# A change to a kernel

A Trainium2 kernel in raw Bass. Each change is traced through the code before it is run; then its result is given, and at the end why.

## The inputs

From the reference program:

~~~python
D_MODEL = 1024
BATCH = 1
SEQ = 512
DEPTH = 2
DEC_BATCH = 1
DEC_SEQ = 32
PAST_LEN = 512
CHUNK = 64
EPS = 1e-6
N_AB = (DEPTH + 1) // 2
N_C = DEPTH // 2
H_A = D_MODEL // 256
DK_A = 128
DV_A = 128
CONV_W = 4
A_QK = H_A * DK_A
A_V = H_A * DV_A
CONV_DIM = 2 * A_QK + A_V
H_B = D_MODEL // 256
HD_B = 128
B_W = H_B * HD_B
FOX_QBLK = 128
HQ_C = D_MODEL // 64
HKV_C = HQ_C // 4
G_C = HQ_C // HKV_C
HD_C = 64
WINDOW = 128
NB_C = WINDOW // CHUNK
H_X = 4
HD_X = 128
MEM_LEN = 256
D_FF = 4 * D_MODEL
AB_IN = CONV_DIM + A_V + 2 * H_A + 3 * B_W + H_B
AB_MIX = A_V + B_W
C_IN = (HQ_C + 2 * HKV_C) * HD_C
C_MIX = HQ_C * HD_C
kernel_name = 'hybrid_stream_gdn_fox_swa_step'
~~~

The reference program's inputs, by name, type and shape:

~~~text
x_prompt: float32 [1, 512, 1024]
mem_prompt: float32 [1, 256, 1024]
x_sample: float32 [1, 32, 1024]
state_gdn: float32 [1, 1, 4, 128, 128]
state_gdn_conv: float32 [1, 1, 3, 1536]
cache_fox_k: float32 [1, 1, 512, 4, 128]
cache_fox_v: float32 [1, 1, 512, 4, 128]
cache_fox_logf: float32 [1, 1, 512, 4]
cache_swa_k: float32 [1, 1, 128, 4, 64]
cache_swa_v: float32 [1, 1, 128, 4, 64]
cache_mem_k: float32 [2, 1, 256, 4, 128]
cache_mem_v: float32 [2, 1, 256, 4, 128]
g_mix: float32 [2, 1024]
w_in_ab: float32 [1, 1024, 3596]
conv_w_a: float32 [1, 4, 1536]
a_log_a: float32 [1, 4]
dt_bias_a: float32 [1, 4]
onorm_g_a: float32 [1, 128]
f_bias_b: float32 [1, 4]
w_out_ab: float32 [1, 1024, 1024]
w_in_c: float32 [1, 1024, 1536]
sinks_c: float32 [1, 16]
w_out_c: float32 [1, 1024, 1024]
g_mem: float32 [2, 1024]
w_xkv: float32 [2, 1024, 1024]
g_cross: float32 [2, 1024]
w_xq: float32 [2, 1024, 512]
w_xo: float32 [2, 512, 1024]
g_mlp: float32 [2, 1024]
w_up: float32 [2, 1024, 4096]
w_down: float32 [2, 4096, 1024]
g_final: float32 [1024]
~~~

## The kernel

This version passes the check below. Parts that the changes do not touch are left out, as marked.

~~~python
import concourse.bass as bass
from concourse import mybir
from contextlib import ExitStack
def build_program(nc, t):
    f32, f32r = mybir.dt.float32, mybir.dt.float32r
    ALU, ACT, AX = mybir.AluOpType, mybir.ActivationFunctionType, mybir.AxisListType
    D = t["x_prompt"].shape[2]
    NPT = t["x_prompt"].shape[1]
    NS = t["x_sample"].shape[1]
    N = NPT + NS
    HALF = N // 2
    KT = D // 128
    H = t["state_gdn"].shape[2]
    HD = 128
    NCONV = t["state_gdn_conv"].shape[3] // 128
    CW = t["conv_w_a"].shape[1]
    PAD = CW - 1
    CH = 64
    PAST = t["cache_fox_k"].shape[2]
# ... lines 20 to 24 left out
    NB = DFF // D
    TT = NPT // 128
    NTOK = TT + 1
    EPS = 1e-6
    BIG = 1e30
    TOK = [(j, 128 * j, 128) for j in range(TT)] + [(TT, NPT, NS)]
    UPAD = PAD + NPT + PAD + NS
    GATES = 3 * H
    LIN = {}
# ... lines 34 to 40 left out
    DRAINED = {}
    for name, panels, tpp in order:
        LIN[name] = (p, q, panels, tpp)
        DRAINED[name] = d
        p, q, d = p + panels, q + panels * tpp, d + panels * tpp // (2 if name[:3] == "mlp" else 1)
    PANELS = p
    def last_tile(name):
        return DRAINED[name] + LIN[name][2] * LIN[name][3]
# ... lines 49 to 55 left out
    with ctx:
        def sem(name):
            return ctx.enter_context(nc.semaphore(name))
        cursor = [(nc.sbuf_base + 31) // 32 * 32]
        def place(name, shape, dt=f32, at=None):
            size = 4
            for n in shape[1:]:
                size *= n
            size = (size + 31) // 32 * 32
            if at is None:
                at = cursor[0]
                cursor[0] += size
            return nc.alloc_sbuf_tensor_at(name, shape, dt, offset=at)
        x = place("x", [128, KT, N])
        xh_at = cursor[0]
        xh = place("xh", [128, KT, N], f32r)
        xl_at = cursor[0]
# ... lines 73 to 76 left out
        rstd = place("rstd", [128, N])
        acc_at = cursor[0]
        acc = place("acc", [128, N])
        sq_at = cursor[0]
        sq = place("sq", [128, 2, N])
        probs = place("probs", [128, 3, N], at=acc_at)
        ident = place("ident", [128, 128])
        ones = place("ones", [128, 128])
# ... lines 85 to 98 left out
        eps_col = place("eps_col", [128, 1])
# ... lines 100 to 107 left out
        ARENA = cursor[0]
        peak = [ARENA]
        def arena(*parts):
            out, at = [], ARENA
            for part in parts:
# ... lines 113 to 115 left out
                size = 4
# ... lines 117 to 123 left out
        (ua, z, vb_f, kb_f, qb_f, vb_n, nF, PT0) = arena(
            ("ua", [128, NCONV, UPAD]), ("z", [128, H, N]),
            ("vb_f", [128, H, N]), ("kb_f", [128, H, N]), ("qb_f", [128, H, N]),
            ("vb_n", [128, NTOK, H * HD]), ("nF", [128, H, N]),
            ("PT0", [128, 2, 5 * 128]))
        gates_at = peak[0] - 4 * 2 * 5 * 128
        size = 4 * KT * GATES
# ... lines 131 to 143 stand in the diff
            tt_ = place(name, shape, dt, at=after_gates[0])
            size = 4
# ... lines 146 to 153 left out
        peak[0] = max(peak[0], after_gates[0])
        gat = [ka_at]
        def gbuf(name, shape):
            b = place(name, shape, f32, at=gat[0])
            size = 4
# ... lines 159 to 166 left out
        AT, um, wT, qe, kd = [gbuf(n, [128, 2, H, 128]) for n in ("AT", "um", "wT", "qe", "kd")]
        S = gbuf("S", [128, 3, H, 128])
# ... lines 169 to 176 stand in the diff
            ("kc_rows", [128, HKV * HDC]), ("vc_rows", [128, HKV * HDC]), ("kcT", [128, 2, WIN]),
            ("PTC", [128, 2, 5 * 128]))
# ... lines 179 to 188 left out
        LP = ctx.enter_context(nc.psum_tensor("LP", [128, 4, 512], f32))
        MP = ctx.enter_context(nc.psum_tensor("MP", [128, 4, 512], f32))
# ... lines 191 to 200 left out
        product_done = sem("product_done")
        drained = sem("drained")
        x_loaded, par_loaded, mask_done = sem("x_loaded"), sem("par_loaded"), sem("mask_done")
        param_turned, param_ready = sem("param_turned"), sem("param_ready")
        x_turned, x_done = sem("x_turned"), sem("x_done")
        sq_ready, sq_used, xh_ready, xs_ready = sem("sq_ready"), sem("sq_used"), sem("xh_ready"), sem("xs_ready")
        stat_done, rstd_ready = sem("stat_done"), sem("rstd_ready")
        act_step, dve_step, pe_step = sem("act_step"), sem("dve_step"), sem("pe_step")
        stored = sem("stored")
# ... lines 210 to 216 stand in the diff
                                                           sem("oh_ready"), sem("ol_ready"))
        inv_pe, inv_act, inv_dve = [[sem(f"inv_{e}{half}") for half in range(2)] for e in ("pe", "act", "dve")]
        rec_pe, rec_act, rec_dve = sem("rec_pe"), sem("rec_act"), sem("rec_dve")
        row_pe, row_act, row_dve = sem("row_pe"), sem("row_act"), sem("row_dve")
        s_loaded = sem("s_loaded")
        mem_loaded, mem_act, mem_dve, mem_pe = sem("mem_loaded"), sem("mem_act"), sem("mem_dve"), sem("mem_pe")
        cx_loaded, cx_pe, cx_act = sem("cx_loaded"), sem("cx_pe"), sem("cx_act")
        cc_loaded, cc_pe, cc_act = sem("cc_loaded"), sem("cc_pe"), sem("cc_act")
        y_pe, y_act, y_dve = sem("y_pe"), sem("y_act"), sem("y_dve")
        arena_free = sem("arena_free")
        rows_pe, rows_act = sem("rows_pe"), sem("rows_act")
        head_sq, head_sum, head_ln, head_exp, head_mul = (sem("head_sq"), sem("head_sum"), sem("head_ln"),
# ... lines 229 to 235 stand in the diff
            GROUP[name] = (len(UNITS), len(units))
            UNITS.extend(units)
# ... lines 238 to 306 left out
        def delta_order(j):
# ... lines 308 to 321 left out
                if i >= 2 and (i - 2) % 4 == 0 or not main:
                    out, rec = out + rec[:1], rec[1:]
# ... lines 324 to 329 stand in the diff
                w, c0 = {"in_a": (t["w_in_ab"][0], 0), "in_b": (t["w_in_ab"][0], 16 * 128 + 2 * H),
                         "in_c": (t["w_in_c"][0], 0), "mem": (t["w_xkv"][l], 0), "xq": (t["w_xq"][l], 0),
                         "out": (t["w_out_ab"][0] if l == 0 else t["w_out_c"][0], 0)}[
                             name if name in ("in_a", "in_b", "in_c") else name[:-1]]
                v = w.rearrange("(k p) n -> p k n", p=128)
                return lambda i: v[:, :, bass.ds(c0 + 256 * i, 256)]
            v = t["w_xo"][l].rearrange("(k p) n -> p k n", p=128)
            return lambda i: v[:, :, bass.ds(512 * i, 512)]
        @block.sync
        def _(sp):
# ... lines 340 to 342 left out
            row = 0
# ... lines 344 to 357 left out
            def load(slot, source, kt, panel):
                if not (isinstance(panel, int) and panel < 2):
                    sp.wait_ge(w_lo, panel - 1)
                sp.dma_start(stage[slot][:, :].rearrange("p (k n) -> p k n", k=kt), source
                             ).then_inc(w_loaded[slot], 16)
# ... lines 363 to 366 left out
            def rest(name, kt=KT):
                p0, _, panels, _ = LIN[name]
                src = loads_of(name)
                if panels > 2:
                    with sp.Fori(1, panels // 2) as i:
                        load(0, src(2 * i), kt, p0 + 2 * i)
                        load(1, src(2 * i + 1), kt, p0 + 2 * i + 1)
            def product(name, kt=KT):
                first_pair(name, kt)
                rest(name, kt)
            def mlp(l):
                p0 = LIN[f"mlp{l}"][0]
# ... lines 379 to 400 left out
            sp.wait_ge(x_done, KT)
            w = t["w_in_ab"][0].rearrange("(k p) n -> p k n", p=128)
            sp.dma_start(w_gate[:, :, 0:2 * H], w[:, :, 16 * 128:16 * 128 + 2 * H]).then_inc(gate_in, 16)
            sp.dma_start(w_gate[:, :, 2 * H:3 * H], w[:, :, w.shape[2] - H:w.shape[2]]).then_inc(gate_in, 16)
# ... lines 405 to 423 stand in the diff
            sp.wait_ge(drained, DRAINED["in_c"] + 4)
            sp.dma_start(kc_rows[:, :], t["cache_swa_k"][0, 0].rearrange("p h d -> p (h d)")).then_inc(cc_loaded, 16)
            sp.dma_start(vc_rows[:, :], t["cache_swa_v"][0, 0].rearrange("p h d -> p (h d)")).then_inc(cc_loaded, 16)
            layer_end(1)
            sp.wait_ge(stored, 16 * STORES_TOTAL)
        @block.gpsimd
        def _(pool):
            n = [0]
            def step(inst):
                inst.then_inc(mask_done, 1)
                n[0] += 1
                pool.wait_ge(mask_done, n[0])
# ... lines 436 to 477 left out
        def _(pe):
# ... lines 479 to 490 left out
            TOKENS = ((0, HALF), (HALF, N))
            def pair(free, Pn, tpp, kt, halves, X, ready, after_first=None):
                for s in range(2):
                    pe.wait_ge(w_lo, Pn + s + 1)
                    for i in range(tpp):
                        tt_ = s * tpp + i
                        if free(tt_) is not None:
                            pe.wait_ge(*free(tt_))
                        tile(tt_ % 2, s, 128 * i, None, kt, halves, X, ready if tt_ == 0 else None
# ... lines 500 to 513 stand in the diff
                    if n:
                        pe.wait_ge(rstd_ready, n)
                    for half, (a, b) in enumerate(TOKENS):
                        mm = pe.matmul(MP[:, half, 0:HALF], ones[:, :], acc[:, a:b], start=True, stop=True)
# ... lines 518 to 524 stand in the diff
                    if u >= 2:
                        pe.wait_ge(ex_ready if UNITS[u - 2]["kind"] == "cross" else nm_ready, u - 1)
                    for g in range(U["G"]):
                        at = g * U["nk"]
# ... lines 529 to 533 left out
                def turn(u):
                    U = UNITS[u]
                    P, G_ = U["P"], U["G"]
# ... lines 537 to 539 left out
                    for g in range(G_):
                        at = g * U["nk"]
# ... lines 542 to 547 left out
                def values(u):
                    U = UNITS[u]
# ... lines 550 to 554 left out
                    for g in range(1 if shared else G_):
                        w = (G_ if shared else 1) * P
                        for c, (n, v) in enumerate(U["v"]):
                            at = (c * G_ + g) * P
# ... lines 559 to 562 left out
                for i in range(-1, count + 3):
                    if 2 <= i < count + 2:
                        turn(u0 + i - 2)
                    if i >= 3:
# ... lines 567 to 572 stand in the diff
            pe.transpose(MP[:, 1, 0:PAD * NCONV], conv_rows[:, :], ident[0:PAD * NCONV, 0:PAD * NCONV]
                         ).then_inc(param_turned, 1)
            pe.wait_ge(x_loaded, 16 * NTOK)
            for k in range(KT):
                if k >= 2:
                    pe.wait_ge(x_done, k - 1)
                for j, a, P in TOK:
                    mm = pe.transpose(LP[:, 2 * (k % 2) + j // TT, (a % NPT):(a % NPT) + P],
                                      x_rows[0:P, j, 128 * k:128 * k + 128], ident[0:P, 0:P])
# ... lines 582 to 621 stand in the diff
                    pe.wait_ge(ol_ready, GROUP["fox_p"][0] + GROUP["fox_p"][1])
                    pe.wait_ge(gate_in, 16 * 3)
                    pe.wait_ge(vpast_in, 16)
                for h in range(H):
# ... lines 626 to 629 left out
                    for j in range(nt):
# ... lines 631 to 636 left out
                        if j < TT:
                            mm = pe.matmul(LP[:, b, 128 * j:512], lf.to_broadcast([P, 128]),
                                           upper[0:P, 0:512 - 128 * j], start=(j == 0),
                                           stop=(j == TT - 1), skip_group_check=True)
                        if sample:
                            m = (ones[:, 0:NS] if j < TT else upper[0:NS, 0:NS])
# ... lines 643 to 670 stand in the diff
                nch = 2 if P == 128 else 1
# ... lines 672 to 686 left out
            def inverse(half, name, j):
                _, a, P = TOK[j]
# ... lines 689 to 772 left out
            for j in range(NTOK + 1):
                for what in delta_order(j):
# ... lines 775 to 777 left out
                        recurrence(what[1], j - 1)
# ... lines 779 to 785 stand in the diff
                for k in range(KT):
# ... lines 787 to 860 left out
        def _(act):
            n = [0]
            def step(inst):
                inst.then_inc(act_step, 1)
                n[0] += 1
            def settled():
                act.wait_ge(act_step, n[0])
            def store(dst, src):
                act.dma_start(dst, src).then_inc(stored, 16)
                STORES[0] += 1
            def split(s, need):
                act.wait_ge(w_loaded[s], need)
                act.copy(wh[s][:, :], stage[s][:, :]).then_inc(w_hi, 1)
# ... lines 874 to 877 left out
            def product(name):
                p0, t0, panels, tpp = LIN[name]
                with act.Fori(0, panels // 2) as i:
                    splits(p0, t0, tpp, i)
            def norm(n_, last=False):
                g = n_
                for k in range(KT):
# ... lines 885 to 888 left out
                    if not last:
                        act.activation(xh[:, k, :], x[:, k, :], ACT.Copy, scale=gain(g, k)).then_inc(xh_ready, 1)
            def make_rstd(n_, squared=False):
                act.wait_ge(stat_done, n_ + 1)
                src = MP[:, 0:2, 0:HALF]
                dst = rstd[:, :].rearrange("p (a n) -> p a n", a=2)
                step(act.activation(dst, src, ACT.Ln, bias=eps_col[:, :], scale=1.0 / D))
                settled()
                if squared:
# ... lines 898 to 904 stand in the diff
                    P, nk, s = U["P"], U["nk"], u % 2
                    act.wait_ge(nm_ready, u + 1)
                    for g in range(U["G"]):
                        at = slice(g * nk, (g + 1) * nk)
                        cross = U["kind"] == "cross"
                        inst = act.activation(probs[0:P, u % 3, at], LP[0:P, 2 * s, at] if cross else probs[0:P, u % 3, at],
                                              ACT.Exp, bias=nm[0:P, s, g:g + 1], scale=U["scale"] if cross else 1.0,
                                              accum_out=rs[0:P, s, g:g + 1])
                    if U["kind"] == "swa":
                        inst = act.activation(es[0:P, s, :], es[0:P, s, :], ACT.Exp)
                    inst.then_inc(ex_ready, 1)
                def pt(u):
                    U = UNITS[u]
                    s, w = u % 2, U["P"] * U["G"]
                    act.wait_ge(tr_ready, u + 1)
                    if u >= 2:
                        act.wait_ge(o_ready, u - 1)
                    full = sum(n_ == 128 for n_, _ in U["v"])
                    inst = act.copy(U["PT"][:, s, 0:full * w], MP[:, s, 0:full * w])
                    if full < len(U["v"]):
                        rows = U["v"][-1][0]
                        inst = act.copy(U["PT"][0:rows, s, full * w:full * w + w], MP[0:rows, s, full * w:full * w + w])
                    inst.then_inc(pt_ready, 1)
                def high(u):
                    U = UNITS[u]
                    act.wait_ge(o_ready, u + 1)
                    act.copy(U["hi"], out_bank(U, u)).then_inc(oh_ready, 1)
                for i in range(count + 3):
                    if 2 <= i < count + 2:
                        pt(u0 + i - 2)
                    if i < count:
# ... lines 936 to 941 stand in the diff
            act.wait_ge(param_ready, 1)
            norm(0)
            split(0, 16)
            split(1, 16)
            make_rstd(0)
# ... lines 947 to 953 stand in the diff
            act.wait_ge(gate_dve, 4)
            act.activation(Gb[:, :, :], Gb[:, :, :], ACT.Exp).then_inc(gate_act, 1)
            act.activation(gate_par[:, 0, :], gate_par[:, 0, :], ACT.Exp).then_inc(gate_act, 1)
            act.wait_ge(gate_act, 5)
            act.activation(Gb[:, :, :], Gb[:, :, :], ACT.Ln, bias=one_col[:, :]).then_inc(gate_act, 1)
            act.wait_ge(gate_dve, GATE_LOGF)
            act.activation(Gb[:, :, 0:H], Gb[:, :, 0:H], ACT.Exp, scale=-1.0).then_inc(gate_act, 1)
# ... lines 961 to 982 stand in the diff
                    b = 2 * (h % 2)
                    inst = act.activation(nF[:, h, 0:512], LP[:, b, 0:512], ACT.Copy, scale=-1.0)
# ... lines 985 to 1028 stand in the diff
                _, a, P = TOK[j]
                nch, par = (2 if P == 128 else 1), j % 2
                act.wait_ge(row_pe, j + 1)
                act.activation(qe[:, par, :, 0:P], MP[:, 0, 0:H * P].rearrange("p (h n) -> p h n", h=H), ACT.Exp)
# ... lines 1033 to 1036 left out
            def inverse(half, name, j):
                _, a, P = TOK[j]
# ... lines 1039 to 1045 left out
                if name == "gram":
                    act.wait_ge(row_act, j + 1)
                    for i in range(2):
                        inst = act.activation(dec[0:P, h0 + i, 0:P], LP[0:P, b0, i * P:i * P + P], ACT.Exp,
                                              bias=gsm[0:P, par, h0 + i:h0 + i + 1])
                elif name == "turns":
                    act.copy(kn[0:P, hs, :], two_heads(b0, 0, 128))
                    for i in range(2):
                        act.activation(vbt[0:P, h0 + i, :], LP[0:P, b0, 256 + 128 * i:384 + 128 * i], ACT.Copy,
                                       scale=Gb[0:P, j, h0 + i:h0 + i + 1])
# ... lines 1056 to 1181 left out
        def _(dve):
            n = [0]
            def step(inst):
                inst.then_inc(dve_step, 1)
                n[0] += 1
                return n[0]
# ... lines 1188 to 1206 left out
            def banks(T):
                s = T % 2
                return LP[:, 2 * s:2 * s + 2, 0:HALF]
            def two(v):
                return v.rearrange("p (a n) -> p a n", a=2)
            def residual_product(name):
                _, t0, panels, tpp = LIN[name]
                with dve.Fori(0, KT // 4) as i:
                    for m in range(4):
                        dve.wait_ge(product_done, t0 + 4 * i + m + 1)
                        dst = x[:, bass.ds(4 * i + m, 1), :].rearrange("p o (a n) -> p (o a) n", a=2)
# ... lines 1218 to 1224 stand in the diff
                    P, nk, s, G_, kind = U["P"], U["nk"], u % 2, U["G"], U["kind"]
                    buf = probs[0:P, u % 3, 0:G_ * nk]
# ... lines 1227 to 1235 left out
                        dve.tensor_scalar(nm[0:P, s, :], nm[0:P, s, :], U["scale"], None, ALU.mult
                                          ).then_inc(nm_ready, 1)
# ... lines 1238 to 1265 left out
                def normed(u):
                    U = UNITS[u]
# ... lines 1268 to 1280 left out
                def low(u):
                    U = UNITS[u]
# ... lines 1283 to 1285 left out
                for i in range(count + 4):
                    turns = ([scored(u0 + i)] if i < count else []) + ([normed(u0 + i - 1)] if 1 <= i <= count else [])
                    while turns:
# ... lines 1289 to 1294 stand in the diff
            step(dve.tensor_scalar(neg_sinks[:, :], sinks[:, :], -1.0, None, ALU.mult))
            for m, w in ((dist_p, 256), (dist_s, WIN + NS)):
# ... lines 1297 to 1309 left out
            dve.tensor_copy(ua[:, :, PAD + NPT:PAD + NPT + PAD].rearrange("p f i -> p i f"),
                            MP[:, 1, 0:PAD * NCONV].rearrange("p (i f) -> p i f", i=PAD)).then_inc(param_ready, 1)
            norm(0)
            dve.wait_ge(gate_act, 1)
            dve.tensor_tensor(wgl[:, :, :], w_gate[:, :, :], wgh[:, :, :].bitcast(f32), ALU.subtract
# ... lines 1315 to 1321 stand in the diff
                    row = ua[:, bass.ds(4 * i + m, 1), :].rearrange("p o n -> p (o n)")
                    dve.tensor_tensor(row[:, PAD:PAD + HALF], LP[:, b, 0:HALF], rstd[:, 0:HALF], ALU.mult)
                    dve.tensor_tensor(row[:, PAD + HALF:PAD + NPT], LP[:, b + 1, 0:NPT - HALF], rstd[:, HALF:NPT],
# ... lines 1325 to 1341 stand in the diff
                return gate_par[:, i:i + 1, :].to_broadcast([128, NTOK, H])
            step(dve.tensor_tensor(G[:, :, H:2 * H], G[:, :, H:2 * H], bc(1), ALU.add))
# ... lines 1344 to 1353 left out
            dve.wait_ge(gate_act, 6)
# ... lines 1355 to 1357 left out
            step(dve.tensor_tensor(Gb[:, :, H:2 * H], Ga[:, :, H:2 * H], bc(0), ALU.mult))
# ... lines 1359 to 1370 stand in the diff
                for i in range(CW):
                    if i == 0:
                        dve.tensor_scalar(b, ua[:, f, 0:NPT], conv_w(0, f), None, ALU.mult)
                        inst = dve.tensor_scalar(e, ua[:, f, PAD + NPT:PAD + NPT + NS], conv_w(0, f), None, ALU.mult)
                    else:
                        dve.wait_ge(conv_dve, 2 + CW * f + i)
                        dve.scalar_tensor_tensor(out=b, in0=ua[:, f, i:i + NPT], scalar=conv_w(i, f), in1=b,
                                                 op0=ALU.mult, op1=ALU.add)
# ... lines 1379 to 1389 stand in the diff
                _, a, P = TOK[j]
# ... lines 1391 to 1395 left out
            def inverse(half, name, j):
                _, a, P = TOK[j]
# ... lines 1398 to 1561 left out
def kernel(**inputs):
# ... lines 1563 to 1573 left out
    _, np_, d = s["x_prompt"]
    ns = s["x_sample"][1]
    _, _, h, dk, dv = s["state_gdn"]
    cw, cdim = s["state_gdn_conv"][2:]
    win, hkv, hdc = s["cache_swa_k"][2:]
    depth, _, mem, hx, hdx = s["cache_mem_k"]
# ... lines 1580 to 1587 left out
    for name, shape in outs:
        t[f"o_{name}"] = nc.dram_tensor(f"o_{name}", shape, _mybir.dt.float32, kind="ExternalOutput").ap()
# ... lines 1590 to 1592 left out
~~~

## The check

Each version is built for the chip and then run in the instruction-level simulator with its race detector on. The run must end, and the outputs must be finite and agree with the reference within bounds. A version can fail by a data race, a semaphore race, a deadlock, NaN or inf, wrong values, a read of memory that it has not written, or a refusal by the build. The simulator fills memory that was never written with NaN and refuses most reads of bytes that still belong to an earlier tile.

## Change 1, to the kernel above

~~~diff
--- before.py
+++ after.py
@@ -131,13 +131,18 @@
         w_gate = place("w_gate", [128, KT, GATES], at=gates_at)
         wgh = place("wgh", [128, KT, GATES], f32r, at=gates_at + size)
         wgl = place("wgl", [128, KT, GATES], f32r, at=gates_at + 2 * size)
-        k_out = place("k_out", [128, 2, H * HD], at=sq_at)
+        k_out = place("k_out", [128, TT, H * HD], at=peak[0] - 4 * (2 * 5 * 128 + H * N))
+        conv_new = place("conv_new", [128, 2, PAD, NCONV], at=gates_at + 3 * size)
+        conv_newT = place("conv_newT", [2 * NCONV * PAD, 128], at=gates_at + 3 * size + 512)
         gT = place("gT", [GATES, N], at=acc_at)
         at = ARENA + 4 * (NCONV * UPAD + H * N)
         at = (at + 31) // 32 * 32
         ka_at = at
         kpT = place("kpT", [128, H, PAST], at=xh_at)
+        kp_rows = place("kp_rows", [128, PAST // 128, H * HD], at=xh_at + 4 * H * PAST)
         vp_n = place("vp_n", [128, PAST // 128, H * HD], at=xl_at)
+        k_out_s = place("k_out_s", [NS, H * HD], at=peak[0])
+        head_squares = place("head_squares", [128, N], at=peak[0] + 4 * H * HD)
         gates_start = peak[0] + 4 * 2 * N
         after_gates = [gates_start]
         def more(name, shape, dt=f32):
@@ -169,8 +174,6 @@
         gsm = gbuf("gsm", [128, 2, 16])
         eg = gbuf("eg", [128, 2, 2, H])
         assert gat[0] <= gates_start
-        conv_new = place("conv_new", [128, 2, PAD, NCONV], at=xl_at)
-        conv_newT = place("conv_newT", [2 * NCONV * PAD, 128], at=xl_at + 1024)
         (q_c, k_c, v_c, v_cn, kc_out, kc_rows, vc_rows, kcT, PTC) = arena(
             ("q_c", [128, 8, N]), ("k_c", [128, 2, N]), ("v_c", [128, 2, N]),
             ("v_cn", [128, NTOK, HKV * HDC]), ("kc_out", [128, 2, HKV * HDC]),
@@ -210,7 +213,7 @@
         relu_ready, hh_ready, hsq_ready, h_ready, down_mul = (sem("relu_ready"), sem("hh_ready"),
                                                               sem("hsq_ready"), sem("h_ready"), sem("down_mul"))
         gate_pe, gate_act, gate_dve = sem("gate_pe"), sem("gate_act"), sem("gate_dve")
-        conv_act, conv_dve, conv_pe = sem("conv_act"), sem("conv_dve"), sem("conv_pe")
+        conv_act, conv_dve = sem("conv_act"), sem("conv_dve")
         turn_pe, turn_act = sem("turn_pe"), sem("turn_act")
         sc_ready, nm_ready, ex_ready, p_ready = sem("sc_ready"), sem("nm_ready"), sem("ex_ready"), sem("p_ready")
         tr_ready, pt_ready, o_ready, oh_ready, ol_ready = (sem("tr_ready"), sem("pt_ready"), sem("o_ready"),
@@ -229,7 +232,7 @@
                                                           sem("head_exp"), sem("head_mul"))
         head_y, head_hi = sem("head_y"), sem("head_hi")
         gate_in, vpast_in = sem("gate_in"), sem("vpast_in")
-        kpast_in = [sem(f"kpast_in{s}") for s in range(2)]
+        kpast_in, conv_turned, conv_out = sem("kpast_in"), sem("conv_turned"), sem("conv_out")
         s_zero, low_done = sem("s_zero"), sem("low_done")
         UNITS, GROUP = [], {}
         def group(name, units):
@@ -324,6 +327,7 @@
             return out + rec
         STORES = [0]
         block = ctx.enter_context(nc.Block())
+        IN_B = (2, 3, 4, 5, 0, 1)
         def loads_of(name):
             l = int(name[-1]) if name[-1].isdigit() else 0
             if name in ("in_a", "in_b", "in_c", "mem0", "mem1", "xq0", "xq1", "out0", "out1"):
@@ -405,19 +409,15 @@
             sp.dma_start(lf_past[:, :, :], t["cache_fox_logf"][0, 0].rearrange("(c p) h -> p c h", p=128)
                          ).then_inc(gate_in, 16)
             rest("in_a")
-            product("in_b")
+            p0 = LIN["in_b"][0]
+            src = loads_of("in_b")
+            for i, panel in enumerate(IN_B):
+                load(i % 2, src(panel), KT, p0 + i)
             first_pair("out0")
-            sp.wait_ge(gate_pe, 1)
-            sp.dma_start(vp_n[:, :, :],
-                         t["cache_fox_v"][0, 0].rearrange("(c p) h d -> p c (h d)", p=128)).then_inc(vpast_in, 16)
-            for c in range(PAST // 128):
-                if c >= 2:
-                    sp.wait_ge(turn_pe, NTOK + c - 1)
-                else:
-                    sp.wait_ge(turn_act, NTOK + 1)
-                sp.dma_start(k_out[:, c % 2, :],
-                             t["cache_fox_k"][0, 0, 128 * c:128 * c + 128].rearrange("p h d -> p (h d)")
-                             ).then_inc(kpast_in[c % 2], 16)
+            sp.wait_ge(product_done, LIN["out0"][1])
+            for dst, src_, signal in ((kp_rows, "cache_fox_k", kpast_in), (vp_n, "cache_fox_v", vpast_in)):
+                sp.dma_start(dst[:, :, :], t[src_][0, 0].rearrange("(c p) h d -> p c (h d)", p=128)
+                             ).then_inc(signal, 16)
             layer_end(0)
             product("in_c")
             first_pair("out1")
@@ -500,14 +500,19 @@
                              ).then_inc(product_done, 1)
                         if tt_ == 0 and after_first is not None:
                             after_first()
-            def product(name, X, ready, kt=KT, halves=TOKENS, after_first=None):
-                p0, _, panels, tpp = LIN[name]
-                d0 = DRAINED[name]
-                pair(lambda n_: (drained, d0 + n_ - 1) if d0 + n_ >= 2 else None, p0, tpp, kt, halves, X, ready,
-                     after_first)
+            def one_pair(name, i, X, ready=None, kt=KT, halves=TOKENS, after_first=None):
+                p0, _, _, tpp = LIN[name]
+                d0 = DRAINED[name] + 2 * tpp * i
+                pair(lambda n_: (drained, d0 + n_ - 1) if not isinstance(d0, int) or d0 + n_ >= 2 else None,
+                     p0 + 2 * i, tpp, kt, halves, X, ready, after_first)
+            def rest(name, X, kt=KT, halves=TOKENS):
+                panels = LIN[name][2]
                 if panels > 2:
                     with pe.Fori(1, panels // 2) as i:
-                        pair(lambda n_: (drained, d0 + 2 * tpp * i + n_ - 1), p0 + 2 * i, tpp, kt, halves, X, None)
+                        one_pair(name, i, X, None, kt, halves)
+            def product(name, X, ready, kt=KT, halves=TOKENS, after_first=None):
+                one_pair(name, 0, X, ready, kt, halves, after_first)
+                rest(name, X, kt, halves)
             def stat(n):
                 def go():
                     pe.wait_ge(sq_used, KT * (n + 1))
@@ -518,7 +523,7 @@
                     mm.then_inc(stat_done, 1)
                 return go
             XS = (xh, xl)
-            def attention(name):
+            def attention(name, also=lambda i: None):
                 u0, count = GROUP[name]
                 def scores(u):
                     U = UNITS[u]
@@ -567,6 +572,7 @@
                         values(u0 + i - 3)
                     if i + 1 < count:
                         scores(u0 + i + 1)
+                    also(i)
             pe.wait_ge(mask_done, MASKS)
             pe.wait_ge(par_loaded, 16 * 16)
             pe.transpose(MP[:, 0, 0:NROW], par_rows[:, :], ident[0:NROW, 0:NROW])
@@ -582,40 +588,39 @@
                 mm.then_inc(x_turned, 1)
             pe.wait_ge(x_done, KT)
             pe.wait_ge(param_ready, 2)
-            product("in_a", XS, (xs_ready, 0), after_first=stat(0))
-            product("in_b", XS, None)
+            one_pair("in_a", 0, XS, (xs_ready, 0), after_first=stat(0))
             pe.wait_ge(gate_act, 1)
             pe.wait_ge(gate_dve, 1)
-            pe.wait_ge(drained, last_tile("in_b"))
+            pe.wait_ge(rstd_ready, 1)
             for k in range(KT):
                 for n_, (w, X) in enumerate(((wgh, xh), (wgh, xl), (wgl, xh))):
                     for half, (a, b) in enumerate(TOKENS):
                         mm = pe.matmul(MP[0:GATES, half, 0:HALF], w[:, k, :], X[:, k, a:b],
                                        start=(k == 0 and n_ == 0), stop=(k == KT - 1 and n_ == 2))
             mm.then_inc(gate_pe, 1)
+            rest("in_a", XS)
             pe.wait_ge(gate_dve, 2)
             for j, a, P in TOK:
                 mm = pe.transpose(MP[0:P, 2, GATES * j:GATES * j + GATES], gT[:, a:a + P], ident[0:GATES, 0:GATES])
             mm.then_inc(gate_pe, 1)
+            def turned(n_, P, source):
+                if n_ >= 4:
+                    pe.wait_ge(turn_act, n_ - 3)
+                for h in range(H):
+                    mm = pe.transpose(MP[0:P, n_ % 4, 128 * h:128 * h + 128], source(h), ident[:, :])
+                mm.then_inc(turn_pe, 1)
+            one_pair("in_b", 0, XS)
+            pe.wait_ge(conv_dve, 1)
+            pe.transpose(MP[0:2 * NCONV * PAD, 3, 0:128], conv_new[:, :, :, :].rearrange("p a i f -> p (a i f)"),
+                         ident[:, :]).then_inc(conv_turned, 1)
+            one_pair("in_b", 1, XS)
+            pe.wait_ge(gate_act, 3)
+            pe.wait_ge(conv_out, 1)
             for j, a, P in TOK:
-                if j >= 2:
-                    pe.wait_ge(turn_act, j - 1)
-                for h in range(H):
-                    pe.transpose(LP[0:P, 2 * (j % 2), 128 * h:128 * h + 128], kb_f[:, h, a:a + P], ident[:, :])
-                for h in range(H):
-                    mm = pe.transpose(LP[0:P, 2 * (j % 2) + 1, 128 * h:128 * h + 128], vb_f[:, h, a:a + P],
-                                      ident[:, :])
-                mm.then_inc(turn_pe, 1)
-            pe.wait_ge(turn_act, NTOK + 1)
-            for c in range(PAST // 128):
-                pe.wait_ge(kpast_in[c % 2], 16 * (c // 2 + 1))
-                if c >= 2:
-                    pe.wait_ge(turn_act, NTOK + 1 + c - 1)
-                for h in range(H):
-                    mm = pe.transpose(LP[:, c % 2, 128 * h:128 * h + 128], k_out[:, c % 2, 128 * h:128 * h + 128],
-                                      ident[:, :])
-                mm.then_inc(turn_pe, 1)
-            pe.wait_ge(turn_act, NTOK + 1 + PAST // 128)
+                turned(j, P, lambda h: kb_f[:, h, a:a + P])
+            one_pair("in_b", 2, XS)
+            for j, a, P in TOK:
+                turned(NTOK + j, P, lambda h: vb_f[:, h, a:a + P])
             def forget_rows(sample):
                 pe.wait_ge(gate_dve, GATE_LOGF)
                 if sample:
@@ -643,28 +648,32 @@
                             mm = pe.matmul(LP[:, b + 1, 0:NS], lf.to_broadcast([P, 128]), m,
                                            start=(j == 0), stop=(j == TT), skip_group_check=True)
                     mm.then_inc(rows_pe, 1)
+            pe.wait_ge(drained, last_tile("in_b"))
             forget_rows(False)
+            pe.wait_ge(kpast_in, 16)
+            for c in range(PAST // 128):
+                turned(2 * NTOK + c, 128, lambda h: kp_rows[:, c, 128 * h:128 * h + 128])
+            pe.wait_ge(turn_act, 2 * NTOK + PAST // 128)
             pe.wait_ge(rows_act, H)
-            attention("fox_p")
+            def delta_sums(i):
+                if i < 0 or i % 2 == 0 or i // 2 >= 2 * H:
+                    return
+                f = i // 2
+                pe.wait_ge(head_sq, f + 1)
+                if f:
+                    pe.wait_ge(head_ln, f)
+                for half, (a, b) in enumerate(TOKENS):
+                    mm = pe.matmul(LP[:, 1 + 2 * half, 0:HALF], ones[:, :], head_squares[:, a:b],
+                                   start=True, stop=True)
+                mm.then_inc(head_sum, 1)
+            attention("fox_p", delta_sums)
+            pe.wait_ge(head_ln, 2 * H)
             forget_rows(True)
             pe.wait_ge(rows_act, 2 * H)
             attention("fox_s")
             pe.wait_ge(ol_ready, GROUP["fox_s"][0] + GROUP["fox_s"][1])
-            def head_sums(first, count):
-                for f in range(first, first + count):
-                    pe.wait_ge(head_sq, f + 1)
-                    if f >= 2:
-                        pe.wait_ge(head_mul, f - 1)
-                    for half, (a, b) in enumerate(TOKENS):
-                        mm = pe.matmul(LP[:, 2 * (f % 2) + half, 0:HALF], ones[:, :], sq[:, f % 2, a:b],
-                                       start=True, stop=True)
-                    mm.then_inc(head_sum, 1)
-            head_sums(0, 2 * H)
-            pe.wait_ge(conv_dve, 1)
-            pe.transpose(MP[0:2 * NCONV * PAD, 0, 0:128], conv_new[:, :, :, :].rearrange("p a i f -> p (a i f)"),
-                         ident[:, :]).then_inc(conv_pe, 1)
             pe.wait_ge(head_mul, 2 * H)
-            pe.wait_ge(conv_act, 2 + NCONV + 1)
+            pe.wait_ge(conv_act, 2 + NCONV)
             pe.wait_ge(gate_act, 7)
             def rows(j):
                 _, a, P = TOK[j]
@@ -779,7 +788,14 @@
                     else:
                         inverse(*what, j)
             pe.wait_ge(rec_act, NTOK)
-            head_sums(2 * H, H)
+            for f in range(2 * H, 3 * H):
+                pe.wait_ge(head_sq, f + 1)
+                if f >= 2 * H + 2:
+                    pe.wait_ge(head_mul, f - 1)
+                for half, (a, b) in enumerate(TOKENS):
+                    mm = pe.matmul(MP[:, 2 * (f % 2) + half, 0:HALF], ones[:, :], sq[:, f % 2, a:b],
+                                   start=True, stop=True)
+                mm.then_inc(head_sum, 1)
             pe.wait_ge(low_done, H)
             def layer_end(l):
                 product(f"out{l}", XS, None)
@@ -898,7 +914,7 @@
                     act.activation(rstd[:, :], rstd[:, :], ACT.Exp, scale=-1.0).then_inc(rstd_ready, 1)
                 else:
                     act.activation(rstd[:, :], rstd[:, :], ACT.Exp, scale=-0.5).then_inc(rstd_ready, 1)
-            def attention(name):
+            def attention(name, also=lambda i: None):
                 u0, count = GROUP[name]
                 def exps(u):
                     U = UNITS[u]
@@ -936,6 +952,7 @@
                         exps(u0 + i)
                     if i >= 3:
                         high(u0 + i - 3)
+                    also(i)
             act.preload_act_table_set("natural_log_exp_and_others")
             act.wait_ge(param_turned, 1)
             act.copy(cols[:, :], MP[:, 0, 0:NROW]).then_inc(param_ready, 1)
@@ -947,7 +964,6 @@
             act.wait_ge(gate_in, 16 * 3)
             act.copy(wgh[:, :, :], w_gate[:, :, :]).then_inc(gate_act, 1)
             product("in_a")
-            product("in_b")
             act.wait_ge(gate_pe, 2)
             act.copy(G[:, 0:TT, :].rearrange("p j c -> p (j c)"), MP[:, 2, 0:GATES * TT]).then_inc(gate_act, 1)
             act.copy(G[0:NS, TT, :], MP[0:NS, 2, GATES * TT:GATES * NTOK]).then_inc(gate_act, 1)
@@ -961,22 +977,38 @@
             act.wait_ge(gate_dve, GATE_LOGF)
             store(t["o_p_fox_logf"][0, 0].rearrange("(j p) h -> p j h", p=128), G[:, 0:TT, 2 * H:3 * H])
             store(t["o_s_fox_logf"][0, 0], G[0:NS, TT, 2 * H:3 * H])
+            act.wait_ge(conv_dve, 2)
+            act.preload_act_table_set("silu_and_others")
+            act.activation(z[:, :, :], z[:, :, :], ACT.Silu).then_inc(conv_act, 2)
+            p0, t0, _, _ = LIN["in_b"]
+            for T in range(NCONV):
+                if T % 2:
+                    act.wait_ge(product_done, t0 + T + 1)
+                    split(T // 2 % 2, 16 * ((p0 + T // 2) // 2 + 2))
+                if T == 7:
+                    for j, a, P in TOK:
+                        row = k_out[:, j, :] if j < TT else k_out_s[:, :]
+                        act.wait_ge(turn_pe, j + 1)
+                        act.copy(row, MP[0:P, j % 4, :]).then_inc(turn_act, 1)
+                    for j, a, P in TOK:
+                        row = k_out[:, j, :] if j < TT else k_out_s[:, :]
+                        act.wait_ge(turn_act, j + 1)
+                        dst = t["o_p_fox_k"][0, 0, a:a + P] if j < TT else t["o_s_fox_k"][0, 0]
+                        store(dst.rearrange("p h d -> p (h d)"), row)
+                act.wait_ge(conv_dve, 2 + CW * (T + 1))
+                act.activation(ua[:, T, 0:N], sq[:, T % 2, :], ACT.Silu).then_inc(conv_act, 1)
+                if T == 4:
+                    act.wait_ge(conv_turned, 1)
+                    act.copy(conv_newT[:, :], MP[0:2 * NCONV * PAD, 3, 0:128]).then_inc(conv_out, 1)
+                    act.wait_ge(conv_out, 1)
+                    R = NCONV * PAD
+                    for s, o in ((0, "o_p_gdn_conv"), (1, "o_s_gdn_conv")):
+                        store(t[o][0, 0].rearrange("i (f p) -> (i f) p", p=128), conv_newT[R * s:R * s + R, :])
+            act.wait_ge(conv_act, 2 + NCONV)
+            act.preload_act_table_set("natural_log_exp_and_others")
             for j, a, P in TOK:
-                act.wait_ge(turn_pe, j + 1)
-                if j >= 2:
-                    act.wait_ge(stored, 16 * STORES[0])
-                step(act.copy(k_out[0:P, j % 2, :], LP[0:P, 2 * (j % 2), :]))
-                act.copy(vb_n[0:P, j, :], LP[0:P, 2 * (j % 2) + 1, :]).then_inc(turn_act, 1)
-                act.wait_ge(turn_act, j + 1)
-                for nm_, src in (("k", k_out[0:P, j % 2, :]), ("v", vb_n[0:P, j, :])):
-                    dst = t[f"o_p_fox_{nm_}"][0, 0, a:a + P] if j < TT else t[f"o_s_fox_{nm_}"][0, 0]
-                    store(dst.rearrange("p h d -> p (h d)"), src)
-            act.wait_ge(stored, 16 * STORES[0])
-            act.nop().then_inc(turn_act, 1)
-            for c in range(PAST // 128):
-                act.wait_ge(turn_pe, NTOK + c + 1)
-                act.copy(kpT[:, :, 128 * c:128 * c + 128].rearrange("p h n -> p h n"),
-                         LP[:, c % 2, :].rearrange("p (h n) -> p h n", h=H)).then_inc(turn_act, 1)
+                act.wait_ge(turn_pe, NTOK + j + 1)
+                act.copy(vb_n[0:P, j, :], MP[0:P, (NTOK + j) % 4, :]).then_inc(turn_act, 1)
             def forget_rows(sample):
                 for h in range(H):
                     act.wait_ge(rows_pe, (H if sample else 0) + h + 1)
@@ -985,44 +1017,50 @@
                     if sample:
                         inst = act.activation(nF[:, h, 512:N], LP[:, b + 1, 0:NS], ACT.Copy, scale=-1.0)
                     inst.then_inc(rows_act, 1)
+            act.wait_ge(stored, 16 * STORES[0])
             forget_rows(False)
-            attention("fox_p")
+            for c in range(PAST // 128):
+                act.wait_ge(turn_pe, 2 * NTOK + c + 1)
+                act.copy(kpT[:, :, 128 * c:128 * c + 128],
+                         MP[:, (2 * NTOK + c) % 4, :].rearrange("p (h n) -> p h n", h=H)).then_inc(turn_act, 1)
+            act.wait_ge(turn_act, 2 * NTOK)
+            for j, a, P in TOK:
+                dst = t["o_p_fox_v"][0, 0, a:a + P] if j < TT else t["o_s_fox_v"][0, 0]
+                store(dst.rearrange("p h d -> p (h d)"), vb_n[0:P, j, :])
+            def delta_rstds(i):
+                f = i // 2
+                if i % 2 or f > 2 * H:
+                    return
+                if f:
+                    act.wait_ge(head_sum, f)
+                    if f >= 2:
+                        act.wait_ge(head_mul, f - 1)
+                    else:
+                        act.wait_ge(drained, last_tile("in_b"))
+                    act.activation(rstd[:, 0:HALF], LP[:, 1, 0:HALF], ACT.Ln, bias=eps_col[:, :])
+                    act.activation(rstd[:, HALF:N], LP[:, 3, 0:HALF], ACT.Ln, bias=eps_col[:, :]
+                                   ).then_inc(head_ln, 1)
+                    act.wait_ge(head_ln, f)
+                    act.activation(rstd[:, :], rstd[:, :], ACT.Exp, scale=-0.5).then_inc(head_exp, 1)
+                if f < 2 * H:
+                    act.activation(head_squares[:, :], ua[:, f, 0:N], ACT.Square).then_inc(head_sq, 1)
+            attention("fox_p", delta_rstds)
             act.wait_ge(ol_ready, sum(GROUP["fox_p"]))
             forget_rows(True)
             attention("fox_s")
-            act.wait_ge(conv_dve, 2)
-            act.preload_act_table_set("silu_and_others")
-            act.activation(z[:, :, :], z[:, :, :], ACT.Silu).then_inc(conv_act, 2)
-            for f in range(NCONV):
-                act.wait_ge(conv_dve, 2 + CW * (f + 1))
-                act.activation(ua[:, f, 0:N], sq[:, f % 2, :], ACT.Silu).then_inc(conv_act, 1)
-            act.wait_ge(conv_act, 2 + NCONV)
-            act.preload_act_table_set("natural_log_exp_and_others")
             def head_square(f, src):
-                if f >= 2:
+                if f >= 2 * H + 2:
                     act.wait_ge(head_sum, f - 1)
                 act.activation(sq[:, f % 2, :], src, ACT.Square).then_inc(head_sq, 1)
             def head_rstd(f, scale):
                 act.wait_ge(head_sum, f + 1)
-                if f >= 2:
-                    act.wait_ge(head_mul, f - 1)
+                act.wait_ge(head_mul, max(f - 1, 2 * H))
                 buf = (rstd, acc)[f % 2]
                 act.activation(buf[:, :].rearrange("p (a n) -> p a n", a=2),
-                               LP[:, 2 * (f % 2):2 * (f % 2) + 2, 0:HALF], ACT.Ln, bias=eps_col[:, :], scale=scale
+                               MP[:, 2 * (f % 2):2 * (f % 2) + 2, 0:HALF], ACT.Ln, bias=eps_col[:, :], scale=scale
                                ).then_inc(head_ln, 1)
                 act.wait_ge(head_ln, f + 1)
                 act.activation(buf[:, :], buf[:, :], ACT.Exp, scale=-0.5).then_inc(head_exp, 1)
-            for f in range(2 * H + 1):
-                if f < 2 * H:
-                    head_square(f, ua[:, f, 0:N])
-                if f:
-                    head_rstd(f - 1, 1.0)
-            act.wait_ge(conv_pe, 1)
-            act.copy(conv_newT[:, :], MP[0:2 * NCONV * PAD, 0, 0:128]).then_inc(conv_act, 1)
-            act.wait_ge(conv_act, 2 + NCONV + 1)
-            R = NCONV * PAD
-            for s, o in ((0, "o_p_gdn_conv"), (1, "o_s_gdn_conv")):
-                store(t[o][0, 0].rearrange("i (f p) -> (i f) p", p=128), conv_newT[R * s:R * s + R, :])
             act.wait_ge(ol_ready, sum(GROUP["fox_s"]))
             act.dma_start(S[:, 2, :, :], t["state_gdn"][0, 0].rearrange("h k v -> k h v")).then_inc(s_loaded, 16)
             def rows(j):
@@ -1218,7 +1256,7 @@
                         dve.tensor_tensor(dst, banks(m), dst, ALU.add).then_inc(x_done, 1)
                         dve.wait_ge(x_done, NORM_BASE[RES[name]] + 4 * i + m + 1)
                         dve.nop().then_inc(drained, 1)
-            def attention(name):
+            def attention(name, also=lambda i: None):
                 u0, count = GROUP[name]
                 def scored(u):
                     U = UNITS[u]
@@ -1289,6 +1327,7 @@
                         turns = [g for g in turns if next(g, "end") != "end"]
                     if i >= 4:
                         low(u0 + i - 4)
+                    also(i)
             step(dve.memset(one_col[:, :], 1.0))
             dve.wait_ge(mask_done, MASKS)
             dve.wait_ge(par_loaded, 16 * 16)
@@ -1315,7 +1354,7 @@
                               ).then_inc(gate_dve, 1)
             dve.wait_ge(rstd_ready, 1)
             ta = LIN["in_a"][1]
-            with dve.Fori(0, NCONV // 4) as i:
+            def four_conv_rows(i):
                 for m in range(4):
                     dve.wait_ge(product_done, ta + 4 * i + m + 1)
                     b = 2 * (m % 2)
@@ -1325,17 +1364,15 @@
                                       ALU.mult)
                     dve.tensor_tensor(row[:, 2 * PAD + NPT:UPAD], LP[:, b + 1, NPT - HALF:HALF], rstd[:, NPT:N],
                                       ALU.mult).then_inc(drained, 1)
+            four_conv_rows(0)
+            dve.wait_ge(gate_pe, 1)
+            dve.tensor_tensor(two(gT[:, :]), MP[0:GATES, 0:2, 0:HALF], two(rstd[0:GATES, :]), ALU.mult
+                              ).then_inc(gate_dve, 1)
+            with dve.Fori(1, NCONV // 4) as i:
+                four_conv_rows(i)
             for m in range(H):
                 dve.wait_ge(product_done, ta + NCONV + m + 1)
                 dve.tensor_tensor(two(z[:, m, :]), banks(m), two(rstd[:, :]), ALU.mult).then_inc(drained, 1)
-            tb = LIN["in_b"][1]
-            for n_, dst in enumerate((qb_f, kb_f, vb_f)):
-                for m in range(H):
-                    dve.wait_ge(product_done, tb + H * n_ + m + 1)
-                    dve.tensor_tensor(two(dst[:, m, :]), banks(m), two(rstd[:, :]), ALU.mult).then_inc(drained, 1)
-            dve.wait_ge(gate_pe, 1)
-            dve.tensor_tensor(two(gT[:, :]), MP[0:GATES, 0:2, 0:HALF], two(rstd[0:GATES, :]), ALU.mult
-                              ).then_inc(gate_dve, 1)
             dve.wait_ge(gate_act, 3)
             dve.wait_ge(par_loaded, 16 * 16)
             def bc(i):
@@ -1359,12 +1396,14 @@
             settled()
             step(dve.tensor_scalar(Gb[:, :, H:2 * H], Gb[:, :, H:2 * H], -1.0, None, ALU.mult))
             dve.tensor_copy(Gb[:, :, 0:H], Ga[:, :, 0:H]).then_inc(gate_dve, 2)
-            attention("fox_p")
-            attention("fox_s")
             dve.tensor_copy(conv_new[:, 0, :, :], ua[:, :, NPT:NPT + PAD].rearrange("p f i -> p i f"))
             dve.tensor_copy(conv_new[:, 1, :, :], ua[:, :, UPAD - PAD:UPAD].rearrange("p f i -> p i f")
                             ).then_inc(conv_dve, 2)
+            tb = LIN["in_b"][1]
             for f in range(NCONV):
+                dve.wait_ge(product_done, tb + f + 1)
+                dve.tensor_tensor(two((kb_f, vb_f, qb_f)[f // H][:, f % H, :]), banks(f), two(rstd[:, :]), ALU.mult
+                                  ).then_inc(drained, 1)
                 if f >= 2:
                     dve.wait_ge(conv_act, 2 + f - 1)
                 b, e = sq[:, f % 2, 0:NPT], sq[:, f % 2, NPT:N]
@@ -1379,11 +1418,15 @@
                         inst = dve.scalar_tensor_tensor(out=e, in0=ua[:, f, PAD + NPT + i:PAD + NPT + i + NS],
                                                         scalar=conv_w(i, f), in1=e, op0=ALU.mult, op1=ALU.add)
                     inst.then_inc(conv_dve, 1)
-            for f in range(2 * H):
-                dve.wait_ge(head_exp, f + 1)
-                dve.scalar_tensor_tensor(out=ua[:, f, 0:N], in0=ua[:, f, 0:N], scalar=HD ** -0.5 if f < H else 1.0,
-                                         in1=(rstd, acc)[f % 2][:, :], op0=ALU.mult, op1=ALU.mult
-                                         ).then_inc(head_mul, 1)
+            def delta_scales(i):
+                f = (i - 3) // 2
+                if i % 2 and 0 <= f < 2 * H:
+                    dve.wait_ge(head_exp, f + 1)
+                    dve.scalar_tensor_tensor(out=ua[:, f, 0:N], in0=ua[:, f, 0:N], in1=rstd[:, :],
+                                             scalar=HD ** -0.5 if f < H else 1.0, op0=ALU.mult, op1=ALU.mult
+                                             ).then_inc(head_mul, 1)
+            attention("fox_p", delta_scales)
+            attention("fox_s")
             dve.wait_ge(gate_act, 7)
             dve.memset(S[:, 0, :, :], 0.0).then_inc(s_zero, 1)
             def rows(j):
~~~

### Trace

1. Hunks in order.
 - Layout: `k_out` becomes [128,4,512] over `nF`; `conv_new`/`conv_newT` move into the `PT0` bytes; `kp_rows` goes in `xh`; `k_out_s` and `head_squares` go at `peak[0]`.
 - Semaphores: `conv_pe` goes; `kpast_in` becomes one semaphore; `conv_turned` and `conv_out` are new.
 - SP: in_b panels load in order (2,3,4,5,0,1); past K and V load after in_b.
 - PE: `one_pair`/`rest`; gate matmuls after the first in_a pair; K, V and past-K transposes through MP banks `n_ % 4`; `delta_sums` inside fox_p on LP banks 1 and 3; late head sums on MP.
 - ACT: in_b splits are merged with conv Silu, K copies and conv stores; V copies; V stores after the past-K copies; `delta_rstds`.
 - DVE: gT early, conv merged with in_b drains, `delta_scales`.

2. Panel order. Panels are 256 columns, two tiles each: q is panels 0-1, k 2-3, v 4-5. Loading gives k, v, q, and DVE drains to `(kb_f, vb_f, qb_f)[f // H]`. These agree.

3. Split counts. At T=1, `split(0, 16*((p0+0)//2+2))` serves panel p0+2, the (p0/2+2)th load of slot 0. T=7 serves p0+5 on slot 1; T=11 serves p0+7, the second panel of out0. Each follows `product_done >= t0+T+1`, so the old weights have been used. Counts hold.

4. Can PE, ACT and DVE lock during in_b? PE needs `conv_out` before the K transposes. ACT gives it at T=4, after `conv_dve >= 2+4*5`. DVE f=4 needs product tile 4, in pair 1, and `conv_act >= 5`, from ACT T=2. Pair 1 needs splits at T=1 and T=3, which need only pair 0. At T=7 ACT waits for five `turn_pe`; the fifth transpose needs `turn_act >= 1`, from the first copy. Tile 8 needs the p0+4 split at T=5. No cycle.

5. MP banks. Banks 0-1 hold gate products read by DVE before `gate_dve` 2; bank 2 is freed by `gate_act >= 3`, bank 3 by `conv_out >= 1`. Afterwards `turned` at n=5 waits `turn_act >= 2`, covering bank 1's n=1; n=13 waits 10, covering n=9. The gate matmul waits `rstd_ready >= 1`, so the statistic has been read.

6. K and V sources. Pair 1's last tile waits for `DRAINED+6`, so `kb_f` tiles 0-3 are written; pair 2's waits cover `vb_f`. `conv_new` is ready at `conv_dve`.

7. Layout in bytes. `nF` is 8704 and `PT0` 5120, so 4*(1280+2176)=13824 puts `k_out` (8192) at `nF`. `conv_newT` ends at 1152+512+512=2176 inside `PT0`. `k_out_s` 2048 plus `head_squares` 2176 is 4224, below the 4352 before `gates_start`. `kpT` plus `kp_rows` is 16384 of `xh`'s 17408. Before `forget_rows(False)` overwrites `nF`, ACT runs `act.wait_ge(stored, 16 * STORES[0])`, which covers the K and conv stores.

8. `kp_rows` and `vp_n` overwrite `xh`/`xl` only after `product_done` reaches all of in_b, and the gate matmuls stand earlier on the PE queue. PE reads `kp_rows` after `kpast_in` 16, and fox_p starts after `turn_act` 14. Closed.

9. The interleaved norms. fox_p has 16 units (4 heads, 4 blocks, from the stated sizes). ACT i=0 squares f=0; PE i=1 sums it; ACT i=2 waits `head_sum` 1 and produces rstd; DVE i=3 scales. At ACT i=16, f=8 needs `head_sum` 8 from PE i=15 and `head_mul` 7 from DVE i=15. DVE i=17 takes f=7. `head_squares` is rewritten only after its sum, and `rstd` only after `head_mul`. Scores of up to 512 keys use LP banks 0 and 2; the output bank's lines are left out, so their independence from banks 1 and 3 is only partly visible.

10. conv aliasing. `probs` lies over `acc` and `sq`. DVE writes `probs` after PE scores, which follow `turn_act` 14, which ACT gives after `conv_act >= 2+NCONV`. Ordered.

11. Late sums. ACT waits `head_mul >= max(f-1, 2*H)`, so `rstd` at f=8 is free. PE enters MP after `rec_act` NTOK; recurrence's bank lines are left out.

12. The removed waits. The old block stored both `k_out` and `vb_n`, then ran `act.wait_ge(stored, 16 * STORES[0])` before `turn_act` could reach NTOK+1, so no V store outlived it. The new code puts its wait before `forget_rows(False)`, and the five V stores come after: `store(dst.rearrange(...), vb_n[0:P, j, :])`. Who waits for these reads to end? Next on ACT come fox_p, `ol_ready`, `forget_rows(True)`, fox_s, `ol_ready`, the S load and `rows`; no printed line among them waits on `stored`. SP's total wait stands at the program's end.

13. Are the `vb_n` bytes written again? From `ka_at`: `vb_f`, `kb_f`, `qb_f` take 3*8704=26112, and `vb_n` occupies 26112-36352. The `gbuf` buffers run contiguously from `ka_at`. Printed ones alone: AT, um, wT, qe, kd at 4096 each is 20480, S 6144, together 26624, already past 26112; left-out entries only push later ones further into or across `vb_n`. So recurrence buffers are placed on bytes that the V stores read. Their writers include `act.dma_start(S[:, 2, ...])`, ACT's `qe` write and DVE's memset of S.

14. Does another chain order them? The PE/ACT/DVE signals show that `vb_n` was copied and that attention finished; none comes from a store's completion. The Trainium skill's DMA page says DMAs through one engine are not ordered and the completion semaphore is the ordering an author has; issuing from ACT's queue is no substitute. Left-out lines might hold a `stored` wait, but the diff shows no added one, and the old code had drained its V stores before this point. The old conv store needed protection only against later writes to `xl`. The hazard is therefore new.

15. Weighing. Counts, bank reuse and schedules hold in what is printed, so no deadlock or wrong weight order is expected. The fault found is a write after read without order: V output stores from `vb_n` against the recurrence buffers over the same SBUF bytes. Values would probably be right in practice, since attention runs long, but a race detector follows semaphores. The forecast is a data race at the first recurrence-buffer write over `vb_n`; the main doubt is a wait on `stored` in left-out lines.

Verdict before the run: it fails with a data race (chance of passing: 36 in 100).

### Result

The version failed with a data race.

~~~text
RaceCondition: Single-core race (core 0)
WRITE(AT_122) without proper synchronization with prior op READ(vb_n_93) that updates stored to 160, but this WRITE only waited on stored >= 144. The prior op is SDMA packets on HWDGE queue of Activation (qActDynamicHW) engines 0,1,2,3,4,5,6,7,8,9,10,11,12,13,14,15 (#9 on engine 0).
Prior Instruction I-10056 : ACT DMACopy wait:S[turn_act]>=10 out=[dt.float32@o_p_fox_v_set:[[512, 128], [1, 512]]] in=[dt.float32@vb_n_93_set:[[2560, 128], [1, 512]]] queue=qActDynamicHW mode=Copy oob_is_err=True cce_op=AluOpType.bypass single_packet=False ant_dge_precooked=True  update:S[stored]+=16
Current Instruction I-12734 : DVE TensorTensor out=[dt.float32@AT_122_set:[[1024, 128], [1, 256]]] in=[dt.float32@LP_set+768:[[2048, 128], [1, 256]], dt.float32@Xm_116_set:[[512, 128], [1, 256]]] op=AluOpType.mult  update:S[dve_step]++1
~~~

## Trying a fix

Steps 12 to 14 found it: nine earlier stores make 144; the first V store from `vb_n`, reaching 160, races DVE's `AT` write. One ACT wait for all fourteen (224), before `forget_rows(True)`, reaches PE through `rows_act` and DVE through fox_s, so it precedes every recurrence write.

~~~diff
--- before.py
+++ after.py
@@ -1047,4 +1047,5 @@
             attention("fox_p", delta_rstds)
             act.wait_ge(ol_ready, sum(GROUP["fox_p"]))
+            act.wait_ge(stored, 16 * STORES[0])
             forget_rows(True)
             attention("fox_s")
~~~

At the patched line `STORES[0]` is 14, and all fourteen stores have been issued, so the wait for 224 ends without help from another engine. DVE's fox_s work needs scores that PE issues after `rows_act` reaches `2 * H`, so the `AT` write inherits the wait. No space or other count changes. The main doubt is a later fault that the first stop hid, in the recurrence or in the late sums on MP, where lines are left out. Chance of passing: 83 in 100.

The patched version passed the check.

The run confirms that waiting for all fourteen stores before `forget_rows(True)` closes the race, and that no other fault the check can see was hidden behind it; the patched version was not run on a chip. It cures the fault. That the order reaches DVE's recurrence writes through the fox_s scores rests partly on left-out lines. It gives up V stores overlapping fox_s; a wait later on ACT, ahead of its recurrence signals, might keep that, but whether it would reach every writer over `vb_n` rests on left-out lines.

## Why change 1 failed

For a later write by a compute engine, a DMA's read of SBUF is known to have ended when its full completion count has been waited for, by that engine or by one whose signal reaches it; signals of compute work issued after the DMA do not by themselves show it. The rule comes from the message, and the Trainium skill's DMA page supports it. Before the change, the `stored` wait ahead of `act.nop().then_inc(turn_act, 1)` gave that order. On a chip nothing orders the pair, but both attention groups run between them, so whether the bytes are actually damaged is unclear (not run).

The trace in hindsight. The forecast was right. Steps 12 to 14 decided it.

Step 13 illustrates the overlap with "ACT's `qe` write and DVE's memset of S". The message names `AT`, which it likely places with its start between 25088 and 28160 from `ka_at`, because its first 1024 bytes meet the first V store's 26112 to 28160. Then `qe` starts above 37376 and S above 45568, both past the end of `vb_n` at 36352, so neither is the writer. The left-out `gbuf` lines hid this.

The result settles step 14's doubt about a `stored` wait in left-out lines: none ordered this pair. Steps 9 and 11 also rested on left-out bank lines; the patched version passed with those banks unchanged.

To carry over. When stores move past a wait on their completion count, recount which stores that wait now covers, then look for every later write to the source buffer's bytes, under any aliased name, before the next such wait.
